# A change to a kernel

A Trainium2 kernel in Tile. Each change is traced through the code before it is run; then its result is given, and at the end why.

## The inputs

From the reference program:

~~~python
D_MODEL = 1024
BATCH = 1
SEQ = 1024
DEPTH = 1
CHUNK = 64
Q_BLOCK = 128
A_QK_DIM = 64
A_V_DIM = 2 * A_QK_DIM
A_HEADS = D_MODEL // 256
A_WIDTH = A_HEADS * A_V_DIM
B_HEAD_DIM = 64
B_HEADS = D_MODEL // 128
B_WIDTH = B_HEADS * B_HEAD_DIM
B_KV_RANK = D_MODEL // 8
IDX_HEADS = 8
IDX_DIM = 64
TOPK_MAX = 256
N_ALIBI_HEADS = A_HEADS + B_HEADS
IN_SPLITS = (
    A_HEADS * 2 * A_QK_DIM,
    A_HEADS * 2 * A_QK_DIM,
    A_WIDTH,
    B_WIDTH,
    B_KV_RANK,
    IDX_HEADS * IDX_DIM,
    IDX_DIM,
    IDX_HEADS,
    2 * D_MODEL,
)
IN_COLS = sum(IN_SPLITS)
N_GROUPS = 4
EXPERTS_PER_GROUP = 4
N_EXPERTS = N_GROUPS * EXPERTS_PER_GROUP
TOP_K_IN_GROUP = 2
D_FF_EXPERT = D_MODEL // 4
LN_EPS = 1e-5
RMS_EPS = 1e-5
DEEPNORM_ALPHA = (2.0 * DEPTH) ** 0.25
DEEPNORM_BETA = (8.0 * DEPTH) ** -0.25
kernel_name = "hybrid_diffattn_dsa_hmoe_block"
~~~

The reference program's inputs, by name, type and shape:

~~~text
x: float32 [1, 1024, 1024]
c: float32 [1, 1024]
ada_w: float32 [1, 1024, 6144]
ada_b: float32 [1, 6144]
w_in: float32 [1, 1024, 4808]
lambda_q1: float32 [1, 64]
lambda_k1: float32 [1, 64]
lambda_q2: float32 [1, 64]
lambda_k2: float32 [1, 64]
a_subln_g: float32 [1, 128]
kv_norm_g: float32 [1, 128]
w_uk: float32 [1, 128, 8, 64]
w_uv: float32 [1, 128, 8, 64]
w_a_proj: float32 [1, 512, 1024]
w_b_proj: float32 [1, 512, 1024]
w_o: float32 [1, 1024, 1024]
ln1_g: float32 [1, 1024]
ln1_b: float32 [1, 1024]
w_group: float32 [1, 1024, 4]
b_group: float32 [1, 4]
w_expert_router: float32 [1, 1024, 16]
b_expert_router: float32 [1, 16]
w_exp_gate: float32 [1, 16, 1024, 256]
w_exp_up: float32 [1, 16, 1024, 256]
w_exp_down: float32 [1, 16, 256, 1024]
ln2_g: float32 [1, 1024]
ln2_b: float32 [1, 1024]
~~~

## The kernel

This version passes the check below. Parts that the changes do not touch are left out, as marked.

~~~python
import math
from contextlib import ExitStack
import numpy as np
import concourse.bass as bass
import concourse.tile as tile
from concourse import mybir
from concourse.bass import ds
from concourse._compat import with_exitstack
FT = mybir.dt.float32
FR = mybir.dt.float32r
BF = mybir.dt.bfloat16
I32 = mybir.dt.int32
# ... lines 13 to 16 left out
OP = mybir.AluOpType
AX = mybir.AxisListType
PSUM = bass.MemoryType.PSUM
DRAM = bass.MemoryType.DRAM
T = 1024
D = 1024
KC = 8
# ... lines 24 to 30 left out
SL_A = [float(SLOPES[i]) for i in (0, 3, 6, 9)]
# ... lines 32 to 37 left out
MPACK_N = [1920, 1920, 384]
SLOTS = {"L": 16, "wr": 2, "wh": 2, "wl": 2, "X": 14, "P": 6, "b": 2}
HALVES = {"pt": 4, "sg": 4}
def run(*gens):
    for g in gens:
        for _ in g:
            pass
def chain(*gens):
    for g in gens:
        yield from g
def weave(*gens):
    live = [[0.0, n, g] for n, g in enumerate(gens)]
    while live:
        x = min(live)
        try:
            x[0] += next(x[2])
        except StopIteration:
            live.remove(x)
@with_exitstack
def block_kernel(ctx: ExitStack, tc, a, out, dbg=None):
    nc = tc.nc
    V, S, G, PE = nc.vector, nc.scalar, nc.gpsimd, nc.tensor
    dma = nc.sync.dma_start
    ET = mybir.EngineType
    cp = ctx.enter_context(tc.tile_pool(name="consts", bufs=1))
    sb = ctx.enter_context(tc.tile_pool(name="sb", bufs=1))
    ps = ctx.enter_context(tc.tile_pool(name="ps", bufs=1, space=PSUM))
    dr = ctx.enter_context(tc.tile_pool(name="dr", bufs=1, space=DRAM))
    def mark(n):
        if dbg:
            dbg(n)
    def s4(name, tag, shape=(128, 1024), dt=FT):
        return sb.tile(list(shape), dt, name=name, tag=tag, bufs=SLOTS[tag])
    def s2(name, tag, shape=(128, 512), dt=FT):
        return sb.tile(list(shape), dt, name=name, tag=tag, bufs=HALVES[tag])
# ... lines 73 to 85 left out
    def tiny(name, w=8, dt=FT, bufs=8, tag=None):
        return sb.tile([128, w], dt, name=name, tag=f"tiny{w}{tag or ''}", bufs=bufs)
    BANKS = {"mm": 2, "lg": 3, "tp": 2, "av": 1}
    def bank(name, tag, shape=(128, 512)):
        return ps.tile(list(shape), FT, name=name, tag=tag, bufs=BANKS[tag])
    def sub(o, i0, i1, e=V):
        e.tensor_tensor(o, i0, i1, op=OP.subtract)
    def copy(o, i, e=None):
        if e is None:
            S.activation(o, i, AF.Copy)
        else:
            e.tensor_copy(o, i)
# ... lines 98 to 101 left out
    def mm3(o, wh, wl, xh, xl, first, last):
        PE.matmul(o, wl, xh, start=first, stop=False)
        PE.matmul(o, wh, xl, start=False, stop=False)
        PE.matmul(o, wh, xh, start=False, stop=last)
# ... lines 106 to 112 left out
    G.iota(jp, pattern=[[1, 128]], base=0, channel_multiplier=-1)
    ident = cp.tile([128, 128], FT, name="ident")
    V.tensor_scalar(ident, jp, 0.0, None, op0=OP.is_equal)
    ident_bf = cp.tile([128, 128], BF, name="ident_bf")
    V.tensor_scalar(ident_bf, jp, 0.0, None, op0=OP.is_equal)
    tri = cp.tile([128, 128], BF, name="tri")
    V.tensor_scalar(tri, jp, 0.0, None, op0=OP.is_gt)
# ... lines 120 to 125 left out
    G.iota(iota_r, pattern=[[1, 128]], base=0, channel_multiplier=0, allow_small_or_imprecise_dtypes=True)
    dist = cp.tile([128, 1024], U16, name="dist")
    uh, ul = [None] * KC, [None] * KC
    def wload(src, n=1024, split=G):
        raw = s4("wraw", "wr")
        dma(raw[:, :n], src)
        h, l = s4("wh", "wh", dt=FR), s4("wl", "wl", dt=FR)
        copy(h[:, :n], raw[:, :n])
        sub(l[:, :n], raw[:, :n], h[:, :n], split)
        return h, l
    def proj(ch, use, split=G, w=None):
        h, l = w or wload(a["w_main"][ch], split=split)
        for half in range(2):
# ... lines 139 to 145 left out
    def split_psum(p, scale=None, n=128):
        h, l = s2("hl", "sg", dt=FR), s2("hl", "sg", dt=FR)
        if scale is None:
            copy(h[:n], p[:n])
            sub(l[:n], p[:n], h[:n])
        else:
            S.activation(h, p, AF.Copy, scale=scale)
            V.scalar_tensor_tensor(l, p, scale, h, op0=OP.mult, op1=OP.subtract)
        return h, l
    def spill(st, half, h, l, n=128):
        t = slice(half * 512, half * 512 + 512)
        dma(st[0, :n, t], h[:n].bitcast(FT))
        dma(st[1, :n, t], l[:n].bitcast(FT))
    def stage(name, n=128):
        return dr.tile([2, n, 1024], FT, name=name, tag=f"st_{name}", bufs=4)
    def stack(dst, st, off, outer):
        G.dma_start(dst, bass.AP(tensor=st.tensor, offset=st.offset + off, ap=[[outer, 2], [1024, 64], [1, 1024]]))
    def stack_q(dst, st):
        for s in range(2):
            stack(dst[s], st, s * 64 * 1024, 128 * 1024)
    def stack_k(hh, ll, st):
        for s in range(2):
            stack(hh[s], st, s * 64 * 1024, 0)
            stack(ll[s], st, (128 + s * 64) * 1024, 0)
# ... lines 170 to 188 left out
    def start_chunk(n, ch):
        src = a["w_ikw"] if ch is None else a["w_main"][ch]
        raw = s4("wraw", "wr")
# ... lines 192 to 195 left out
        sub(l[:, :nn], raw[:, :nn], h[:, :nn], G)
# ... lines 197 to 199 left out
    for n in range(3):
        tag = ("lg", "lg", "mm")[n]
        banks.append([bank("ps0", tag), bank("ps0", tag if n != 1 else "av")])
    def u_chunk(j):
        w = [s4("adaw", "X") for _ in range(2)]
        for i in range(2):
            dma(w[i], a["ada_a"][j, :, i * 1024:i * 1024 + 1024])
        xt = s4("xt", "X")
        dma(xt, a["xT"][:, j, :])
        acc = s2("mod", "pt")[:, 0:256]
        for k in range(KC):
# ... lines 211 to 215 left out
        p = bank("pmod", "tp", (128, 2))
# ... lines 217 to 220 left out
        h, l = s4("uh", "L", dt=FR), s4("ul", "L", dt=FR)
        V.tensor_scalar(xt, xt, modc[:, j, 1:2], modc[:, j, 0:1], op0=OP.mult, op1=OP.add)
        copy(h, xt)
        sub(l, xt, h, G)
        uh[j], ul[j] = h, l
    def u_mm(j, n):
        h, l, m = W0[n]
        c = slice(j * m, j * m + m)
        for half in range(2):
            t = slice(half * 512, half * 512 + 512)
            mm3(banks[n][half][:m], h[:, c], l[:, c], uh[j][:, t], ul[j][:, t], j == 0, j == KC - 1)
# ... lines 232 to 241 left out
    for j in range(3, KC):
# ... lines 243 to 248 left out
    for n in range(3):
        u_mm(KC - 1, n)
    dtmp = s4("dtmp", "X")
    G.iota(dtmp, pattern=[[1, 1024]], base=-896, channel_multiplier=-1, allow_small_or_imprecise_dtypes=True)
    S.activation(dist, dtmp, AF.Abs)
    for half in range(2):
        use_ikw(half, banks[0][half])
    ik = [s4("ik", "X", dt=FR) for _ in range(2)]
    stack(ik[0], ikst, 0, 0)
    stack(ik[1], ikst, 64 * 1024, 0)
    def iq_stacks(c):
        iq[2 * c], iq[2 * c + 1] = s4("iq", "X", dt=FR), s4("iq", "X", dt=FR)
        stack_q(iq[2 * c:2 * c + 2], iqst[c])
    for n in (1, 2):
        for half in range(2):
            h, l = split_psum(banks[n][half])
            spill(iqst[n - 1], half, h, l)
        iq_stacks(n - 1)
    mark("projections of the index queries")
    run(proj_hl(CH_IQ + 2, iqst[2], then=lambda: iq_stacks(2)), proj_hl(CH_IQ + 3, iqst[3], then=lambda: iq_stacks(3)))
    iw = cp.tile([128, 8, 8], FT, name="iw")
    p = bank("piw", "tp", (128, 64))
# ... lines 271 to 273 left out
    sc = [s4(f"sc{i}", "P") for i in range(5)]
    def scv(qb):
        i, o = PACK[qb]
        return sc[i][:, o:o + (qb + 1) * 128]
    def scores():
        for qb in range(2, NB):
            L = (qb + 1) * 128
            for c0 in range(0, L, 512):
                n = min(512, L - c0)
                acc = scv(qb)[:, c0:c0 + n]
                for h in range(8):
                    p = bank("psc", "lg")
                    q = iq[h][:, qb * 128:qb * 128 + 128]
                    PE.matmul(p[:, :n], q, ik[1][:, c0:c0 + n], start=True, stop=False)
                    PE.matmul(p[:, :n], q, ik[0][:, c0:c0 + n], start=False, stop=True)
                    r = s2("relu", "pt")
                    S.activation(r[:, :n], p[:, :n], AF.Relu)
                    w = iw[:, qb, h:h + 1]
                    if h == 0:
# ... lines 293 to 299 stand in the diff
        mark("top-k")
        hl = [s4(f"hl{i}", "X", (128, 2, 1024), U16) for i in range(5)]
        def part(qb, w):
            i, o = PACK[qb]
            return hl[i][:, w, o:o + (qb + 1) * 128]
        for i in range(5):
            n = PACK_N[i]
            m = s4("key", "X", dt=I32)
            V.tensor_scalar(m[:, :n], sc[i][:, :n].bitcast(I32), 31, 0x7FFFFFFF, op0=OP.arith_shift_right, op1=OP.bitwise_and)
            V.tensor_tensor(m[:, :n], m[:, :n], sc[i][:, :n].bitcast(I32), op=OP.bitwise_xor)
            mv = m[:, :n].bitcast(U16).rearrange("p (n two) -> p two n", two=2)
            copy(hl[i][:, 0, :n].bitcast(I16), mv[:, 1].bitcast(I16), V)
            copy(hl[i][:, 1, :n], mv[:, 0], V)
            yield 2.9 * n / 1024
        junk = s4("junk", "b", (128, 2048), BF)
        ones_row = junk[:, 1024:2048]
        V.memset(ones_row, 1.0)
        yield from search([7, 3, 2], [6, 5, 4], part, junk, ones_row)
    def search(*args):
        *groups, part, junk, ones_row = args
        NQ = 3
        def tk(name, dt=FT):
            return tiny(name, 4, dt=dt, tag="k", bufs=24)
        def count(gr, w, thr, signed):
            dst = tk("cnt")
            for i, qb in enumerate(gr):
                x = part(qb, w)
                if signed:
                    x = x.bitcast(I16)
                V.tensor_scalar(junk[:, :(qb + 1) * 128], x, thr[:, i:i + 1], None, op0=OP.is_ge, op1=OP.add,
                                accum_out=dst[:, i:i + 1])
            return dst[:, :NQ]
        def keep(x, dt=FT):
            t = cp.tile([128, 4], dt, name=x)
            return t[:, :NQ]
        thr, vhi, need, need2, tval = {}, {}, {}, {}, {}
        for g, gr in enumerate(groups):
            thr[g] = tk("thr")
            V.memset(thr[g], 0.0)
        for b in range(15, -1, -1):
            for g, gr in enumerate(groups):
# ... lines 341 to 344 left out
                yield 1.9
        for g, gr in enumerate(groups):
# ... lines 347 to 352 left out
            for i, qb in enumerate(gr):
                V.scalar_tensor_tensor(part(qb, 1), part(qb, 0).bitcast(I16), vhi[g][:, i:i + 1], part(qb, 1),
                                       op0=OP.is_equal, op1=OP.mult)
            yield 4.5
            thr[g] = tk("thr")
            V.memset(thr[g], 32768.0)
        for b in range(15, -1, -1):
            for g, gr in enumerate(groups):
# ... lines 361 to 366 left out
                yield 2.0
        for g, gr in enumerate(groups):
# ... lines 369 to 373 left out
            sub(need2[g], need[g], cnt)
# ... lines 375 to 383 left out
            yield 2.5
        for g, gr in enumerate(groups):
            for i, qb in enumerate(gr):
                L = (qb + 1) * 128
                t = tval[g][:, i:i + 1]
                eq = s2("eq", "pt", (128, 1024), BF)
                V.tensor_scalar(eq[:, :L], scv(qb), t, None, op0=OP.is_equal)
                cs = s4("cs", "b")
                V.tensor_tensor_scan(cs[:, :L], ones_row[:, :L], eq[:, :L], 0.0, OP.mult, OP.add)
                e2 = s2("e2", "pt", (128, 1024), BF)
                V.scalar_tensor_tensor(e2[:, :L], cs[:, :L], need2[g][:, i:i + 1], eq[:, :L], op0=OP.is_le, op1=OP.mult)
                V.scalar_tensor_tensor(eq[:, :L], scv(qb), t, e2[:, :L], op0=OP.is_gt, op1=OP.add)
                V.tensor_scalar(e2[:, :L], eq[:, :L], -1.0, -BIG, op0=OP.add, op1=OP.mult)
# ... lines 397 to 403 stand in the diff
        for j in range(n):
            PE.matmul(p[:, j:j + 1], src_sq[:, j * 128:j * 128 + 128], one_f[:, 1:2], start=True, stop=True)
        copy(dst, p, V)
    def kv():
# ... lines 408 to 413 stand in the diff
            sq = s2("cksq", "sg")
            S.activation(sq, ck[:, t], AF.Square)
            rms_cols(sq, ms[:, half * 4:half * 4 + 4])
        yield from proj(CH_KV, use)
        V.tensor_scalar(ms, ms, EPS, None, op0=OP.add)
        S.activation(ms, ms, AF.Sqrt)
        V.reciprocal(ms, ms)
        for half in range(2):
            t = slice(half * 512, half * 512 + 512)
            p = bank("pbc", "tp")
            for j in range(4):
# ... lines 425 to 433 stand in the diff
        for g in range(4):
            acc = s4("macc", "b")
            for k in range(KC):
                w = s4("adaw", "X")
                dma(w, a["ada_b"][g, k])
                if k == 0:
                    V.tensor_scalar(acc, w, cond[:, 0:1], None, op0=OP.mult)
                else:
                    V.scalar_tensor_tensor(acc, w, cond[:, k:k + 1], acc, op0=OP.mult, op1=OP.add)
                yield 0.0
            for q in range(2):
                p = bank("pmr", "av")
                PE.matmul(p[0:1], one_f[:, 0:1], acc[:, q * 512:q * 512 + 512], start=True, stop=True)
                br = s2("br", "sg")
                o = g * 1024 + q * 512
                dma(br[0:1], a["ada_brow"][0:1, o:o + 512])
                V.tensor_tensor(br[0:1], p[0:1], br[0:1], op=OP.add)
                dma(mod_d[0:1, o:o + 512], br[0:1])
    gates_d = dr.tile([16, 128, 1024], FT, name="gates_d")
    def gates():
        mark("gates")
        mr = mod_rows()
        for g in range(16):
            def use_g(half, p, g=g):
# ... lines 458 to 471 stand in the diff
    lp = lamt[:, 256:384]
    lt = cp.tile([128, 8], FT, name="lt")
    V.tensor_tensor(lp, lamt[:, 0:128], lamt[:, 128:256], op=OP.mult)
    V.reduce_sum(lt[:, 0:2], lp.rearrange("p (a b) -> p a b", a=2), axis=AX.X)
    S.activation(lt[:, 2:4], lt[:, 0:2], AF.Exp)
    nlam = cp.tile([128, 1], FT, name="nlam")
# ... lines 478 to 484 stand in the diff
        G.memset(t[0:64, 960:1024], BIG)
        return t
    def softmax_rows(q, hh, ll, bias, L, sel=None):
        P = s4("P", "P")
        mx = tiny("mx")
        for n_, c0 in enumerate(range(0, L, 512)):
            n = min(512, L - c0)
            p = bank("plg", "lg")
            PE.matmul(p[:, :n], q, ll[:, c0:c0 + n], start=True, stop=False)
            PE.matmul(p[:, :n], q, hh[:, c0:c0 + n], start=False, stop=sel is None)
            if sel is not None:
                PE.matmul(p[:, :n], ident_bf, sel[:, c0:c0 + n], start=False, stop=True)
            V.tensor_tensor_reduce(P[:, c0:c0 + n], p[:, :n], bias[:, c0:c0 + n], 1.0, mx[:, 5:6] if n_ else 3.0e38,
                                   OP.add, OP.min, mx[:, 0:1] if n_ or L <= 512 else mx[:, 5:6])
        S.activation(P[:, :L], P[:, :L], AF.Exp, bias=mx[:, 0:1], scale=-1.0, accum_out=mx[:, 1:2])
        return P, mx
    def transposed_pairs(Ps, i):
        for b0 in range(0, 2 * i + 2, 2):
            p = bank("ptr", "tp")
# ... lines 504 to 511 left out
            h, l = s2("pth", "pt", dt=FR), s2("ptl", "pt", dt=FR)
            copy(h[:, :n], p[:, :n])
            sub(l[:, :n], p[:, :n], h[:, :n])
            yield b0, 0, 256, h[:, 0:256], l[:, 0:256]
            if last:
                yield b0 + 1, 128, 128, h[:, 256:384], l[:, 256:384]
            else:
                yield b0 + 1, 0, 256, h[:, 256:512], l[:, 256:512]
    pend = []
    def pipelined(rows, tail):
        for i in range(4):
            Ps = []
            todo = pend.pop() if pend else iter(())
            for qb in (2 * i, 2 * i + 1):
                Ps.append(rows(qb))
                yield 0.5 + 0.28 * (qb + 1)
                for _ in range(2):
                    if next(todo, None):
                        yield 0.9
            for _ in todo:
                yield 0.9
            pend.append(tail(i, Ps))
    def flush():
        while pend:
# ... lines 536 to 541 stand in the diff
        q = [s4("aq", "X", dt=FR), s4("aq", "X", dt=FR)]
        vh, vl = s4("avh", "X", dt=FR), s4("avl", "X", dt=FR)
        hh, ll = [None, None], [None, None]
        for s in range(2):
            hh[s], ll[s] = s4("akh", "X", dt=FR), s4("akl", "X", dt=FR)
        stq, stk = stage("aq"), stage("ak")
        A[h] = (q, hh, ll, vh, vl)
        def use_v(half, p):
            vt = s2("vt", "sg")
            copy(vt, p)
            pv = bank("pvt", "tp")
            for j in range(4):
                PE.transpose(pv[:, j * 128:j * 128 + 128], vt[:, j * 128:j * 128 + 128], ident)
            t = slice(half * 512, half * 512 + 512)
            copy(vh[:, t], pv)
            sub(vl[:, t], pv, vh[:, t])
        yield from proj(CH_AV + h, use_v)
        yield from proj_hl(CH_AQ + h, stq, -0.125, then=lambda: stack_q(q, stq))
        yield from proj_hl(CH_AK + h, stk, then=lambda: stack_k(hh, ll, stk))
    def a_attend(h):
        mark("A attention")
        q, hh, ll, vh, vl = A.pop(h)
        bias = bias_tile(SL_A[h])
        def rows(qb):
            L = (qb + 1) * 128
            bv = bias[:, 896 - 128 * qb:1024]
            qs = slice(qb * 128, qb * 128 + 128)
            P0, m0 = softmax_rows(q[0][:, qs], hh[0], ll[0], bv, L)
            P1, m1 = softmax_rows(q[1][:, qs], hh[1], ll[1], bv, L)
            V.reciprocal(m0[:, 2:3], m0[:, 1:2])
            S.activation(P0[:, :L], P0[:, :L], AF.Copy, scale=m0[:, 2:3])
            V.reciprocal(m1[:, 2:3], m1[:, 1:2])
            V.tensor_tensor(m1[:, 3:4], m1[:, 2:3], nlam, op=OP.mult)
            V.scalar_tensor_tensor(P0[:, :L], P1[:, :L], m1[:, 3:4], P0[:, :L], op0=OP.mult, op1=OP.add)
            return P0
        def tail(i, Ps):
            y = bank("py", "av", (128, 256))
            last = 2 * i + 1
            for kb, c0, n, th, tl in transposed_pairs(Ps, i):
                if kb % 2 == 0 and kb:
                    yield True
                kv_ = slice(kb * 128, kb * 128 + 128)
                mm3(y[:, c0:c0 + n], vh[:, kv_], vl[:, kv_], th, tl, kb == 0, kb == last)
# ... lines 585 to 646 stand in the diff
            L = (qb + 1) * 128
            sel = None
# ... lines 649 to 659 stand in the diff
                    yield True
                st = v[kb // 4][:, kb % 4, s, :]
                PE.matmul(y[:, c0:c0 + n], st, tl, start=kb == 0, stop=False)
                PE.matmul(y[:, c0:c0 + n], st, th, start=False, stop=kb == last)
            tmp = sb.tile([128, 256], FT, name="yo", tag="yo", bufs=2)
            copy(tmp[s * 64:s * 64 + 64], y[64:128])
            V.tensor_tensor(yb[s * 64:s * 64 + 64, i * 256:i * 256 + 256], y[0:64], tmp[s * 64:s * 64 + 64], op=OP.add)
            yield True
# ... lines 668 to 676 stand in the diff
        for half in range(2):
            t = slice(half * 512, half * 512 + 512)
            p = bank("pbc", "tp")
            rr = s2("rr", "sg")
            r = rden[:, half * 4:half * 4 + 4, 2 * c:2 * c + 2].unsqueeze(3).to_broadcast([128, 4, 2, 64])
            copy(rr.rearrange("p (j s e) -> p j s e", j=4, s=2), r, G)
            for j in range(4):
                PE.transpose(p[:, j * 128:j * 128 + 128], rr[:, j * 128:j * 128 + 128], ident)
            V.tensor_tensor(yb[:, t], yb[:, t], p, op=OP.mult)
            copy(ybh[c][:, t], yb[:, t])
            sub(ybl[c][:, t], yb[:, t], ybh[c][:, t])
# ... lines 688 to 703 stand in the diff
        V.reciprocal(ms[:, 0], ms[:, 0])
        V.tensor_tensor(ms[:, 0], ms[:, 0], ms[:, 1], op=OP.mult)
        for h in range(4):
            oh, ol = s4("yah", "L", dt=FR), s4("yal", "L", dt=FR)
            yah.append(oh)
            yal.append(ol)
            for half in range(2):
                t = slice(half * 512, half * 512 + 512)
                y = s2("ya", "sg")
                dma(y, ya_d[h, :, t])
                p = bank("pbc", "tp")
                for j in range(4):
                    i = h * 8 + half * 4 + j
                    PE.transpose(p[:, j * 128:j * 128 + 128], ms[:, 0, i:i + 1].to_broadcast([128, 128]), ident)
                V.scalar_tensor_tensor(y, y, gsub, p, op0=OP.mult, op1=OP.mult)
# ... lines 719 to 758 stand in the diff
        tag = "b" if k == 0 else "P" if k < 3 else "L"
        raw = s4("wraw", "wr")
        dma(raw, a["w_o"][k])
        h_, l_ = s4("woh", tag, dt=FR), s4("wol", tag, dt=FR)
        copy(h_, raw)
        sub(l_, raw, h_)
        woh.append(h_)
        wol.append(l_)
    acc_d = dr.tile([1152, 1024], FT, name="acc_d")
    u2_d = dr.tile([1024, 1040], FT, name="u2_d")
    g1r = row(mod_d, 0, "L")
    gA, bA = row(a["rows"], 0, "L"), row(a["rows"], 1024, "L")
    gU, bU = row(mod_d, 2048, "L"), row(mod_d, 1024, "L")
    G.tensor_scalar(gU, gU, 1.0, None, op0=OP.add)
    tmp = s4("tmp", "L")
    V.tensor_tensor(tmp, bA, gU, op=OP.mult)
    V.tensor_tensor(bU, bU, tmp, op=OP.add)
    V.tensor_tensor(gU, gU, gA, op=OP.mult)
    G.tensor_scalar(gA, gA, ALPHA, None, op0=OP.mult)
    G.tensor_scalar(bA, bA, ALPHA, None, op0=OP.mult)
    wr = cp.tile([128, 8, 20], FT, name="wr")
    dma(wr, a["w_r"])
    brr = cp.tile([128, 20], FT, name="brr")
    dma(brr, a["b_r"][0:1, :].to_broadcast([128, 20]))
    rl = cp.tile([128, NB, 20], FT, name="rl")
    def norm_stats(r):
        st = tiny("bn", 12, bufs=4)
# ... lines 786 to 790 left out
        S.activation(mv[:, 3:4], mv[:, 2:3], AF.Sqrt)
        V.reciprocal(mv[:, 4:5], mv[:, 3:4])
        return mv
    def out_mm(tb, f, k, p):
        half, tt = tb // 4, (tb % 4) * 128
        fs = slice(f * 512, f * 512 + 512)
        mm3(p, mxh[half][k // 2][:, k % 2, tt:tt + 128], mxl[half][k // 2][:, k % 2, tt:tt + 128],
            woh[k][:, fs], wol[k][:, fs], k == 0, k == KC - 1)
    rt_ = {}
    def out_evac(tb, f, p):
        fs = slice(f * 512, f * 512 + 512)
        if f == 0:
            xr = s4("xr", "wr")
            dma(xr, a["x"][tb * 128:tb * 128 + 128, :])
            rt_[tb] = (xr, s4("r", ("wh", "wl")[tb % 2]))
        xr, r = rt_[tb]
        V.tensor_tensor(r[:, fs], p, g1r[:, fs], op=OP.mult)
    def out_norm(tb):
        xr, r = rt_[tb]
        V.scalar_tensor_tensor(r, xr, ALPHA, r, op0=OP.mult, op1=OP.add)
        mv = norm_stats(r)
        V.tensor_scalar(r, r, mv[:, 0:1], mv[:, 4:5], op0=OP.subtract, op1=OP.mult)
        V.tensor_tensor(xr, r, gA, op=OP.mult)
        V.tensor_tensor(r, r, gU, op=OP.mult)
        if tb < NB - 1:
            G.tensor_tensor(r, r, bU, op=OP.add)
        else:
            V.tensor_tensor(r, r, bU, op=OP.add)
        G.tensor_tensor(xr, xr, bA, op=OP.add)
        dma(u2_d[tb * 128:tb * 128 + 128, 0:1024], r)
        dma(acc_d[tb * 128:tb * 128 + 128, :], xr)
    def router(tb):
        xr, r = rt_.pop(tb)
        p2 = bank("prl", "av", (128, 20))
        for hf in range(2):
            ut = s2("ut", "pt")
            p = bank("put", "tp")
# ... lines 828 to 831 left out
            for k in range(4):
                PE.matmul(p2, ut[:, k * 128:k * 128 + 128], wr[:, hf * 4 + k, :], start=hf + k == 0, stop=hf * 4 + k == KC - 1)
        V.tensor_tensor(rl[:, tb, :], p2, brr, op=OP.add)
    zt = s2("zt", "sg")
    G.memset(zt, 0.0)
    for f in range(2):
        dma(acc_d[1024:1152, f * 512:f * 512 + 512], zt)
    pb = {(tb, f): bank("po", "mm" if tb == 0 else "lg") for tb in range(2) for f in range(2)}
    for k in range(KC):
# ... lines 841 to 847 left out
    for tb in range(2, NB):
        for f in range(2):
            p = bank("po", "mm")
            for k in range(KC):
# ... lines 852 to 860 left out
    mark("routing")
    rt, big, E = carve("X", ((16, NB, 4), FT), ((NB, 4, 4), FT), ((3, NB, 16), FT))
    E = [E[:, k] for k in range(3)]
    comb, Eb, base, idv = carve("X", ((NB, 16), FT), ((18, 16), BF), ((NB, 16), FT), ((2, 128), FT))
# ... lines 865 to 868 left out
    desc4 = cp.tile([128, NB, 4], FT, name="desc4")
    G.iota(desc4, pattern=[[0, NB], [-1, 4]], base=4, channel_multiplier=0, allow_small_or_imprecise_dtypes=True)
    r1 = cp.tile([128, 12, NB], FT, name="r1")
    def first_max(x, oh, mx, tmp):
        V.reduce_max(mx, x, axis=AX.X)
        V.tensor_tensor(oh, x, b4(mx), op=OP.is_equal)
        V.tensor_tensor(oh, oh, desc4, op=OP.mult)
        V.reduce_max(tmp, oh, axis=AX.X)
        V.tensor_tensor(oh, oh, b4(tmp), op=OP.is_equal)
# ... lines 878 to 881 left out
    S.activation(rv(1), rv(1), AF.Exp)
    V.reduce_sum(r1[:, 2], rv(1), axis=AX.X)
    V.reciprocal(r1[:, 2], r1[:, 2])
    V.tensor_tensor(big, el, rv(0).unsqueeze(3).to_broadcast([128, NB, 4, 4]), op=OP.mult)
    V.reduce_sum(rv(2), big.rearrange("p b g e -> p b e g"), axis=AX.X)
    first_max(rv(2), rv(3), r1[:, 3], r1[:, 1])
    V.scalar_tensor_tensor(rv(4), rv(3), -3.0e38, rv(2), op0=OP.mult, op1=OP.add)
    first_max(rv(4), rv(5), r1[:, 4], r1[:, 1])
    V.tensor_tensor(r1[:, 5], r1[:, 4], r1[:, 3], op=OP.subtract)
    S.activation(r1[:, 5], r1[:, 5], AF.Exp)
# ... lines 892 to 900 left out
    V.tensor_tensor(comb, comb, E[2], op=OP.add)
    dma(u2_d.rearrange("(b p) c -> p b c", p=128)[:, :, 1024:1040], comb)
    V.memset(Eb, 0.0)
    V.tensor_tensor(Eb[:, 8:16], E[0], E[1], op=OP.add)
    pfx = bank("pfx", "mm", (128, NB + 1, 16))
# ... lines 906 to 908 left out
    G.iota(base, pattern=[[0, NB], [1024, 16]], base=0, channel_multiplier=0, allow_small_or_imprecise_dtypes=True)
    V.tensor_tensor(base, pfx[:, 0:8, :], base, op=OP.add)
    cnt16 = cp.tile([128, 16], FT, name="cnt16")
    copy(cnt16, pfx[:, 8, :], V)
    tok = cp.tile([128, NB], FT, name="tok")
    G.iota(tok, pattern=[[128, NB]], base=1, channel_multiplier=1, allow_small_or_imprecise_dtypes=True)
    colr = cp.tile([128, 2, NB], FT, name="colr")
    remr = cp.tile([128, 2, NB], FT, name="remr")
    for k in range(2):
        V.tensor_tensor(E[k], E[k], base, op=OP.mult)
        V.reduce_sum(r1[:, 9 + k], E[k], axis=AX.X)
    posi = cp.tile([128, 2, NB], I32, name="posi")
    posj = cp.tile([128, 2, NB], I32, name="posj")
    copy(posi, r1[:, 9:11], V)
    V.tensor_scalar(posj, posi, 7, None, op0=OP.logical_shift_right)
    V.tensor_scalar(posi, posi, 127, None, op0=OP.bitwise_and)
    copy(colr, posj, V)
    copy(remr, posi, V)
    pidx = bank("pidx", "lg", (128, 128))
# ... lines 928 to 935 stand in the diff
            n_ += 1
    pcol = cp.tile([128, 1], FT, name="pcol")
    G.iota(pcol, pattern=[[0, 1]], base=1025, channel_multiplier=1, allow_small_or_imprecise_dtypes=True)
    idxg = cp.tile([128, 128], U32, name="idxg")
    idxs = cp.tile([128, 128], U32, name="idxs")
    V.tensor_scalar(idv[:, 0], pidx, -1.0, 0.0, op0=OP.add, op1=OP.max)
    copy(idxg, idv[:, 0], V)
    V.tensor_scalar(idv[:, 1], pidx, 0.0, pcol, op0=OP.is_equal, op1=OP.mult)
    V.scalar_tensor_tensor(idv[:, 1], pidx, -1.0, idv[:, 1], op0=OP.add, op1=OP.add)
    copy(idxs, idv[:, 1], V)
    mark("experts")
    g2r = row(mod_d, 3072, "b")
    cj, sel16, ocol, obf, flb = carve("X", ((8,), FT), ((16,), FT), ((16,), FT), ((16,), BF), ((2,), BF))
    lsti = cp.tile([128, 40], I32, name="lsti")
    pj, qj = carve("X", ((2,), I32), ((2,), I32))
    G.iota(pj[:, 0:1], pattern=[[0, 1]], base=0, channel_multiplier=1)
# ... lines 952 to 956 left out
    V.tensor_tensor(sel16, sel16, cnt16, op=OP.mult)
    V.reduce_sum(cj[:, 2:3], sel16, axis=AX.X)
# ... lines 959 to 963 left out
    pov = bank("pov", "av", (128, 20))
# ... lines 965 to 973 left out
    def load_expert(src, tag):
        wh, wl = [], []
        for q in range(6):
            raw = s4("eraw", "P")
            dma(raw, src(q))
            h_, l_ = s4("ewh", tag, dt=FR), s4("ewl", tag, dt=FR)
            copy(h_, raw)
            sub(l_, raw, h_)
            wh.append(h_)
            wl.append(l_)
        return wh, wl
    def gather(ig):
        xg = s4("xg", "L", (128, 1040))
        G.indirect_dma_start(out=xg, out_offset=None, in_=u2_d, in_offset=bass.IndirectOffsetOnAxis(ap=ig, axis=0))
        return xg
    def transpose_x(xg):
        xh, xl = s4("xh", "wh", dt=FR), s4("xl", "wl", dt=FR)
        for hf in range(2):
            p = bank("pxt", "tp")
            for k in range(4):
                PE.transpose(p[:, k * 128:k * 128 + 128], xg[:, (hf * 4 + k) * 128:(hf * 4 + k) * 128 + 128], ident)
            t = slice(hf * 512, hf * 512 + 512)
            copy(xh[:, t], p)
            sub(xl[:, t], p, xh[:, t])
        return xh, xl
    def gate_up(w, x):
        (wh, wl), (xh, xl) = w, x
        p = bank("pgu", "lg")
        for k in range(KC):
            ws = slice((k % 2) * 512, (k % 2) * 512 + 512)
            mm3(p, xh[:, k * 128:k * 128 + 128], xl[:, k * 128:k * 128 + 128], wh[k // 2][:, ws], wl[k // 2][:, ws],
                k == 0, k == KC - 1)
        sg = s2("sg", "sg", (128, 256))
        S.activation(sg, p[:, 0:256], AF.Silu)
        V.tensor_tensor(sg, sg, p[:, 256:512], op=OP.mult)
        return sg
    def hidden(sg):
        p = bank("pht", "av", (128, 256))
        for k in range(2):
            PE.transpose(p[:, k * 128:k * 128 + 128], sg[:, k * 128:k * 128 + 128], ident)
        hh, hl_ = s2("hh", "pt", (128, 256), FR), s2("hl", "pt", (128, 256), FR)
        copy(hh, p)
        sub(hl_, p, hh)
        return hh, hl_
    def down(w, h, wcol, isc):
        (wh, wl), (hh, hl_) = w, h
        ot = s4("ot", "wr")
        for f in range(2):
            p = bank("pdn", "mm")
            fs = slice(f * 512, f * 512 + 512)
            for k in range(2):
                hs = slice(k * 128, k * 128 + 128)
                mm3(p, hh[:, hs], hl_[:, hs], wh[4 + k][:, fs], wl[4 + k][:, fs], k == 0, k == 1)
            V.scalar_tensor_tensor(ot[:, fs], p, wcol, g2r[:, fs], op0=OP.mult, op1=OP.mult)
        G.indirect_dma_start(out=acc_d, out_offset=bass.IndirectOffsetOnAxis(ap=isc, axis=0), in_=ot, in_offset=None,
# ... lines 1029 to 1080 left out
    lg = row(a["rows"], 2048, "P")
# ... lines 1082 to 1087 left out
        V.tensor_tensor(r, r, lg, op=OP.mult)
        G.tensor_tensor(r, r, lb, op=OP.add)
# ... lines 1090 to 1134 left out
~~~

## The check

Each version is built for the chip and then run in the instruction-level simulator with its race detector on. The run must end, and the outputs must be finite and agree with the reference within bounds. A version can fail by a data race, a semaphore race, a deadlock, NaN or inf, wrong values, a read of memory that it has not written, or a refusal by the build. The simulator fills memory that was never written with NaN and refuses most reads of bytes that still belong to an earlier tile. Tile gives a tile its slot at its first write; tiles of one tag take their slots in the order in which the code first writes them, while other ready work may be reordered; a deadlock over slots is found when the kernel is built.

## Change 1, to the kernel above

~~~diff
--- before.py
+++ after.py
@@ -293,7 +293,7 @@
                         V.tensor_scalar(acc, r[:, :n], w, 0.0, op0=OP.mult, op1=OP.add)
                     else:
                         V.scalar_tensor_tensor(acc, r[:, :n], w, acc, op0=OP.mult, op1=OP.add)
-                    yield n / 512 * 0.17
+                    yield n / 512 * 0.6
             V.memset(scv(qb)[0:64, L - 64:L], -3.0e38)
     mask_d = dr.tile([3, 128, 2048], BF, name="mask_d")
     def topk():
@@ -397,7 +397,7 @@
                 j, o = MPACK[qb]
                 G.dma_start(mask_d[j, :, o:o + L], e2[:, :L])
                 yield L / 1024 * 4.7
-    ckst = stage("ck")
+    ck2 = []
     def rms_cols(src_sq, dst):
         n = src_sq.shape[1] // 128
         p = bank("prms", "tp", (128, n))
@@ -408,6 +408,8 @@
         mark("latent")
         ms = cp.tile([128, 8], FT, name="ckms")
         ck = s4("ck", "X")
+        ckh, ckl = s4("ckh", "X", dt=FR), s4("ckl", "X", dt=FR)
+        ck2.extend((ckh, ckl))
         def use(half, p):
             t = slice(half * 512, half * 512 + 512)
             copy(ck[:, t], p)
@@ -425,9 +427,43 @@
                 b = half * 4 + j
                 PE.transpose(p[:, j * 128:j * 128 + 128], ms[:, b:b + 1].to_broadcast([128, 128]), ident)
             V.scalar_tensor_tensor(ck[:, t], ck[:, t], gkv, p, op0=OP.mult, op1=OP.mult)
-            h, l = split_psum(ck[:, t])
-            spill(ckst, half, h, l)
+            copy(ckh[:, t], ck[:, t])
+            sub(ckl[:, t], ck[:, t], ckh[:, t])
         yield 2.0
+    bv_d = dr.tile([4, 2, 128, 1024], FT, name="bv_d")
+    bk_d = [stage("bk") for _ in range(4)]
+    def b_keys():
+        mark("B keys")
+        uw = []
+        for n in ("w_uk", "w_uv"):
+            t = s4(n, "X", (128, 2, 512), FR)
+            raw = s2(n, "sg")
+            dma(raw, a[n])
+            copy(t[:, 0], raw)
+            sub(t[:, 1], raw, t[:, 0])
+            uw.append(t)
+        uk, uv = uw
+        ckh, ckl = ck2
+        for c in range(4):
+            cs = slice(c * 128, c * 128 + 128)
+            for half in range(2):
+                t = slice(half * 512, half * 512 + 512)
+                p = bank("pbk", "mm")
+                mm3(p, uk[:, 0, cs], uk[:, 1, cs], ckh[:, t], ckl[:, t], True, True)
+                h_, l_ = split_psum(p)
+                spill(bk_d[c], half, h_, l_)
+                yield 0.7
+                p = bank("pbv", "mm", (128, 4, 128))
+                for k in range(4):
+                    kc = slice((half * 4 + k) * 128, (half * 4 + k) * 128 + 128)
+                    mm3(p[:, k], ckh[:, kc], ckl[:, kc], uv[:, 0, cs], uv[:, 1, cs], True, True)
+                for q in range(2):
+                    v = s2("bvs", "sg", (128, 2, 2, 128), FR)
+                    pr = p[:, 2 * q:2 * q + 2].rearrange("p k (h e) -> p k h e", h=2)
+                    copy(v[:, :, :, 0:64], pr)
+                    sub(v[:, :, :, 64:128], pr, v[:, :, :, 0:64])
+                    dma(bv_d[c, half, :, q * 512:q * 512 + 512], v.rearrange("p a b c -> p (a b c)").bitcast(FT))
+                yield 1.3
     mod_d = dr.tile([1, 4096], FT, name="mod_d")
     def mod_rows():
         mark("mod rows")
@@ -458,14 +494,14 @@
                 o = s2("gt", "sg")
                 S.activation(o, p, AF.Sigmoid)
                 dma(gates_d[g, :, half * 512:half * 512 + 512], o)
-                for _ in range(2):
+                for _ in range(4):
                     next(mr, None)
             yield from proj(CH_G + g, use_g)
         yield from mr
     bq_d = [stage("bq") for _ in range(4)]
-    def b_queries():
+    def b_queries(cs):
         mark("bq")
-        for c in range(4):
+        for c in cs:
             yield from proj_hl(CH_BQ + c, bq_d[c], -0.125)
     lamt = s2("lamt", "sg")
     dma(lamt[:, 0:256], a["lam"][0:1, :].to_broadcast([128, 256]))
@@ -478,7 +514,7 @@
     sub(lt[:, 4:5], lt[:, 2:3], lt[:, 3:4])
     V.tensor_scalar(nlam, lt[:, 4:5], LAM_INIT, -1.0, op0=OP.add, op1=OP.mult)
     mark("scores")
-    weave(chain(scores(), topk()), chain(kv(), gates(), b_queries()))
+    weave(chain(scores(), (1.4 * y for y in topk())), chain(kv(), gates(), b_queries((0, 1)), b_keys()))
     def bias_tile(slope):
         t = s4("bias", "b")
         S.activation(t, dist, AF.Copy, scale=slope)
@@ -536,6 +572,8 @@
             for _ in pend.pop():
                 yield 0.9
     ya_d = dr.tile([4, 128, 1024], FT, name="ya_d")
+    yams = cp.tile([128, 2, 32], FT, name="yams")
+    done = set()
     A = {}
     def a_project(h):
         mark("A projections")
@@ -585,62 +623,39 @@
             yo = sb.tile([128, 256], FT, name="yo", tag="yo", bufs=2)
             copy(yo, y)
             dma(ya_d[h, :, i * 256:i * 256 + 256], yo)
+            sq = sb.tile([128, 256], FT, name="yq", tag="yo", bufs=2)
+            S.activation(sq, yo, AF.Square)
+            V.tensor_scalar(sq, sq, 3.0e38, None, op0=OP.min)
+            rms_cols(sq, yams[:, 0, h * 8 + 2 * i:h * 8 + 2 * i + 2])
+            done.add((h, i))
             yield True
         return pipelined(rows, tail)
-    ck, uw = [], {}
-    def b_weights():
-        mark("B weights")
-        for n, tag in (("w_uk", "wr"), ("w_uv", "wl")):
-            t = uw[n] = s4(n, tag, (128, 2, 512), FR)
-            raw = s2(n, "sg")
-            dma(raw, a[n])
-            copy(t[:, 0], raw)
-            sub(t[:, 1], raw, t[:, 0])
-        for i in range(2):
-            ck.append(s4("ck", "X", dt=FR))
-            G.dma_start(ck[i], ckst[i])
-        yield 1.0
-    B = {}
+    B, bvt = {}, {}
     msk = []
     def load_masks():
-        for j, tag in ((0, "wh"), (1, "wh"), (2, "wl")):
-            t = s4("mask", tag, (128, 2048), BF)
+        for j, tag in ((0, "wh"), (1, "wh"), (2, "")):
+            if tag:
+                t = s4("mask", tag, (128, 2048), BF)
+            else:
+                t = sb.tile([128, MPACK_N[j]], BF, name="mask2", tag="oh", bufs=3)
             dma(t[:, :MPACK_N[j]], mask_d[j, :, :MPACK_N[j]])
             msk.append(t)
-    def b_project(c):
-        mark("B projections")
-        cs = slice(c * 128, c * 128 + 128)
-        (ckh, ckl), uk, uv = ck, uw["w_uk"], uw["w_uv"]
-        q = [s4("bq", "X", dt=FR), s4("bq", "X", dt=FR)]
-        v = [s4("bv", "X", (128, 4, 2, 128), FR) for _ in range(2)]
-        hh, ll = [None, None], [None, None]
-        for s in range(2):
-            hh[s], ll[s] = s4("bkh", "X", dt=FR), s4("bkl", "X", dt=FR)
-        B[c] = (q, hh, ll, v)
-        stack_q(q, bq_d[c])
-        for half in range(2):
-            p = bank("pbv", "mm", (128, 4, 128))
-            for k in range(4):
-                kc = slice((half * 4 + k) * 128, (half * 4 + k) * 128 + 128)
-                mm3(p[:, k], ckh[:, kc], ckl[:, kc], uv[:, 0, cs], uv[:, 1, cs], True, True)
-            pr = p.rearrange("p k (h e) -> p k h e", h=2)
-            copy(v[half][:, :, :, 0:64], pr)
-            sub(v[half][:, :, :, 64:128], pr, v[half][:, :, :, 0:64])
-            yield 1.3
-        stk = stage("bk")
-        for half in range(2):
-            t = slice(half * 512, half * 512 + 512)
-            p = bank("pbk", "mm")
-            mm3(p, uk[:, 0, cs], uk[:, 1, cs], ckh[:, t], ckl[:, t], True, True)
-            h_, l_ = split_psum(p)
-            spill(stk, half, h_, l_)
-            yield 0.7
-        stack_k(hh, ll, stk)
+    def b_load(c, s):
+        if s == 0:
+            bvt[c] = [s4("bv", "X", (128, 4, 2, 128), FR) for _ in range(2)]
+            for half in range(2):
+                G.dma_start(bvt[c][half].rearrange("p a b c -> p (a b c)"), bv_d[c, half])
+        q, hh, ll = [s4("bqkk"[:2] + n, "X", dt=FR) for n in "qhl"]
+        B[c, s] = q, hh, ll
+        stack(q, bq_d[c], s * 64 * 1024, 128 * 1024)
+        stack(hh, bk_d[c], s * 64 * 1024, 0)
+        stack(ll, bk_d[c], (128 + s * 64) * 1024, 0)
     rden = cp.tile([128, NB, 8], FT, name="rden")
     ybh, ybl = [None] * 4, [None] * 4
     def b_attend(c, s, yb):
         mark("B attention")
-        q, hh, ll, v = B[c]
+        q, hh, ll = B.pop((c, s))
+        v = bvt[c]
         hd = 2 * c + s
         bias = bias_tile(SL_B[hd])
         def rows(qb):
@@ -649,11 +664,11 @@
             if qb >= 2:
                 j, o = MPACK[qb]
                 sel = msk[j][:, o:o + L]
-            P, m = softmax_rows(q[s][:, qb * 128:qb * 128 + 128], hh[s], ll[s], bias[:, 896 - 128 * qb:1024], L, sel)
+            P, m = softmax_rows(q[:, qb * 128:qb * 128 + 128], hh, ll, bias[:, 896 - 128 * qb:1024], L, sel)
             V.reciprocal(rden[:, qb, hd:hd + 1], m[:, 1:2])
             return P
         def tail(i, Ps):
-            y = bank("pyb", "mm", (128, 256))
+            y = bank("pyb", "av", (128, 256))
             last = 2 * i + 1
             for kb, c0, n, th, tl in transposed_pairs(Ps, i):
                 if kb % 2 == 0 and kb:
@@ -668,9 +683,13 @@
             if s == 1 and i == 3:
                 b_scale(c, yb)
         return pipelined(rows, tail)
-    def b_attend2(c):
-        yb = s4("yb", "P")
-        for s in range(2):
+    heads = [(c, s) for c in range(4) for s in range(2)]
+    def b_main():
+        for n, (c, s) in enumerate(heads):
+            if s == 0:
+                yb = s4("yb", "P")
+            if n + 1 < len(heads):
+                b_load(*heads[n + 1])
             yield from b_attend(c, s, yb)
     def b_scale(c, yb):
         ybh[c], ybl[c] = s4("ybh", "L", dt=FR), s4("ybl", "L", dt=FR)
@@ -688,16 +707,9 @@
     yah, yal = [], []
     def a_norm():
         mark("A norm")
-        ms = cp.tile([128, 2, 32], FT, name="yams")
-        for h in range(4):
-            for half in range(2):
-                t = slice(half * 512, half * 512 + 512)
-                y = s2("ya", "sg")
-                dma(y, ya_d[h, :, t])
-                S.activation(y, y, AF.Square)
-                V.tensor_scalar(y, y, 3.0e38, None, op0=OP.min)
-                rms_cols(y, ms[:, 0, h * 8 + half * 4:h * 8 + half * 4 + 4])
-                yield 1.0
+        ms = yams
+        while (3, 3) not in done:
+            yield 1.0
         V.tensor_scalar(ms[:, 1], ms[:, 0], 2.27e36, 1.0 - LAM_INIT, op0=OP.is_lt, op1=OP.mult)
         V.tensor_scalar(ms[:, 0], ms[:, 0], EPS, None, op0=OP.add)
         S.activation(ms[:, 0], ms[:, 0], AF.Sqrt)
@@ -719,40 +731,57 @@
                 copy(oh[:, t], y)
                 sub(ol[:, t], y, oh[:, t])
                 yield 1.5
+    def merge_a():
+        mark("merge A")
+        for c in range(KC):
+            raw = s4("wraw", "wr")[:, 0:512]
+            w = s4("wab", "wl", (128, 2, 512), FR)
+            dma(raw, a["w_ab"][c, :, 0:512])
+            copy(w[:, 0], raw)
+            sub(w[:, 1], raw, w[:, 0], G)
+            for half in range(2):
+                t = slice(half * 512, half * 512 + 512)
+                g = s2("gate", "sg")
+                dma(g, gates_d[c, :, t])
+                p = bank("pab", "mm")
+                for k in range(4):
+                    cs = slice(k * 128, k * 128 + 128)
+                    mm3(p, w[:, 0, cs], w[:, 1, cs], yah[k][:, t], yal[k][:, t], k == 0, k == 3)
+                V.tensor_tensor(g, p, g, op=OP.mult)
+                dma(gates_d[c, :, t], g)
+                yield 9.0
     run(a_project(0))
     for h in range(3):
         weave(a_attend(h), a_project(h + 1))
     load_masks()
-    weave(a_attend(3), chain(b_weights(), b_project(0)))
-    run(flush())
-    for c in range(4):
-        side = [b_project(c + 1)] if c < 3 else []
-        if c == 1:
-            side.append(a_norm())
-        weave(b_attend2(c), chain(*side))
+    b_load(0, 0)
+    weave(a_attend(3), b_queries((2, 3)))
+    weave(b_main(), chain(a_norm(), merge_a()))
     run(flush())
     mark("merge")
     def mixed(name):
         return [[s4(name, "X" if half == 0 or k < 3 else "P", (128, 2, 512), FR) for k in range(4)] for half in range(2)]
     mxh, mxl = mixed("mxh"), mixed("mxl")
     for c in range(KC):
-        wh, wl = wload(a["w_ab"][c], split=V)
+        raw = s4("wraw", "wr")[:, 0:512]
+        w = s4("wab", "wl", (128, 2, 512), FR)
+        dma(raw, a["w_ab"][c, :, 512:1024])
+        copy(w[:, 0], raw)
+        sub(w[:, 1], raw, w[:, 0], G)
         for half in range(2):
             t = slice(half * 512, half * 512 + 512)
-            part_ = []
-            for b, (xh, xl) in enumerate(((yah, yal), (ybh, ybl))):
-                g = s2("gate", "sg")
-                dma(g, gates_d[b * 8 + c, :, t])
-                p = bank("pab", "mm")
-                for k in range(4):
-                    cs = slice((b * 4 + k) * 128, (b * 4 + k) * 128 + 128)
-                    mm3(p, wh[:, cs], wl[:, cs], xh[k][:, t], xl[k][:, t], k == 0, k == 3)
-                V.tensor_tensor(g, p, g, op=OP.mult)
-                part_.append(g)
-            G.tensor_tensor(part_[0], part_[0], part_[1], op=OP.add)
+            ga, g = s2("gate", "sg"), s2("gate", "sg")
+            dma(ga, gates_d[c, :, t])
+            dma(g, gates_d[8 + c, :, t])
+            p = bank("pab", "mm")
+            for k in range(4):
+                cs = slice(k * 128, k * 128 + 128)
+                mm3(p, w[:, 0, cs], w[:, 1, cs], ybh[k][:, t], ybl[k][:, t], k == 0, k == 3)
+            V.tensor_tensor(g, p, g, op=OP.mult)
+            V.tensor_tensor(g, g, ga, op=OP.add)
             h_ = mxh[half][c // 2][:, c % 2, :]
-            copy(h_, part_[0])
-            sub(mxl[half][c // 2][:, c % 2, :], part_[0], h_)
+            copy(h_, g)
+            sub(mxl[half][c // 2][:, c % 2, :], g, h_)
     mark("w_o")
     woh, wol = [], []
     for k in range(KC):
@@ -928,8 +957,8 @@
     n_ = 0
     for k in range(2):
         for b in range(NB):
-            A_ = sb.tile([128, 128], FR, name="ohA", tag="ohA", bufs=2)
-            B_ = sb.tile([128, 128], FR, name="ohB", tag="ohB", bufs=2)
+            A_ = sb.tile([128, 128], FR, name="ohA", tag="oh", bufs=3)
+            B_ = sb.tile([128, 128], FR, name="ohB", tag="oh", bufs=3)
             V.tensor_scalar(A_, iota_r, remr[:, k, b:b + 1], None, op0=OP.is_equal)
             V.tensor_scalar(B_, iota_r, colr[:, k, b:b + 1], tok[:, b:b + 1], op0=OP.is_equal, op1=OP.mult)
             PE.matmul(pidx, A_, B_, start=n_ == 0, stop=n_ == 15)
~~~

### Trace

1. Hunks in order.
 - `scores` yield weight changes from 0.17 to 0.6: code order of the weave only.
 - `ckst = stage("ck")` becomes the list `ck2`; `kv` writes `ckh`, `ckl` on tag X (14 slots).
 - New `bv_d`, `bk_d` in DRAM and `b_keys`: X tiles `w_uk`, `w_uv`, sg tiles, mm banks.
 - `gates` advances `mod_rows` four times per half (tag b, bank av).
 - `b_queries(cs)` is split into (0, 1) and (2, 3); the first weave gains `b_keys` and a 1.4 factor.
 - `yams`, `done`; the A tail squares `yo` into `yq` (tag yo, 2 slots) and calls `rms_cols` (bank tp).
 - `b_weights` and `b_project` go; `load_masks` puts mask 2 on tag "oh"; `b_load` fills X tiles.
 - `b_attend` takes per-head q, hh, ll; `pyb` moves from mm to av; `b_main` replaces `b_attend2`.
 - `a_norm` waits on `done`; `merge_a` is new; the merge reads only the B half of `w_ab`.
 - The last weaves are reordered; `ohA` and `ohB` share tag "oh", 3 slots.

2. X slots in the first weave. `iq` holds 8 and `ik` 2; `ck`, `ckh`, `ckl` bring 13 and one `adaw` 14. `hl` is first written after the last `scores` trip, so by then the ten index tiles have had their last read. Afterwards: 5 `hl`, 1 `key`, 2 latent tiles, `uk` and `uv`, which is 10, plus possibly an `adaw`. Fourteen suffice.

3. Who writes the latent before `b_keys`? `copy(ckh[:, t], ck[:, t])` and `sub(ckl[:, t], ...)` run for both halves in `kv`. `ck2.extend` executes in the same generator, ahead of `b_keys` in the chain. `ckh, ckl = ck2` then sees two elements.

4. Value layout. For c=0, half=0, q=0, `p[:, 0:2]` becomes [128, 2, 2, 64], stored in columns 0:64 and 64:128 of a (128, 2, 2, 128) tile, 512 elements, into `bv_d[0, 0, :, 0:512]`. With q=1 the range is 512:1024. The reload in `b_load` fills (128, 4, 2, 128), 1024 elements, in the same k, h, e order. For kb=5, `v[1][:, 1, s, :]` selects token block 5. The float32 to float32r load counts as a cast, which the Trainium skill's page on DMA ties to GpSimd, and `G.dma_start` issues it.
 Four groups share the `pbv` bank, each with start=True. The skill's PSUM page says that the first-matmul flag clears bits over the bank, not data; each group ends before the next starts, so finished columns survive.

5. Tag b: does `cs` meet a live `macc` beside `junk`? `scores` now weighs 4224/512 × 8 × 0.6 = 39.6, and 32 search steps of 1.9 × 1.4 add about 85 before the second bit search. `mod_rows` has 32 yields and gets 8 steps per gate, so it ends early in the fifth gate. The cost of a `proj` trip is in left-out lines, but the new rate only advances `macc` within the gates.

6. The A tail. `yo` is first written, then `sq`: two slots of tag yo, each finished inside the tail. `sq` has 256 columns, so `rms_cols` makes n=2 and fills `yams[:, 0, h*8+2*i : h*8+2*i+2]`. The last, h=3 and i=3, writes 30:32. All 32 columns are written before `(3, 3)` is in `done`. That last tail sits in `pend` after the A weave and is drained by the first `pipelined` trip of `b_main`, while `a_norm` yields 1.0 each time, so the Python loop ends.

7. Bank av has one slot. `pipelined` exhausts `todo` before it appends the next tail, so `py` and `pyb` never overlap in code order. `merge_a` uses mm, which `pyb` has left.

8. Now the masks against the moved projections. The order at the end is:
 `load_masks()`
 `b_load(0, 0)`
 `weave(a_attend(3), b_queries((2, 3)))`
 `weave(b_main(), chain(a_norm(), merge_a()))`.
 `load_masks` takes `(0, "wh"), (1, "wh")` and writes both with `dma(t[:, :MPACK_N[j]], ...)`. `SLOTS` gives "wh" 2, so both slots are then held by masks.
 `b_queries` calls `proj_hl(CH_BQ + c, bq_d[c], -0.125)`. The body of `proj_hl` is in left-out lines; it takes a channel index as `proj` does, and this call passes no weights. `proj` opens with `h, l = w or wload(a["w_main"][ch], split=split)`, and `wload` has `s4("wh", "wh", dt=FR)`. Question: can that weight tile get a slot?

9. Trace the release. Earlier "wh" tiles, from `a_project(3)`, finish and give their two slots to the masks, because first writes of one tag follow code order. The next "wh" tile is the weight of chunk c=2. It needs mask 0 or mask 1 released, which needs that mask's last read.
 The reads are `sel = msk[j][:, o:o + L]` in `rows` of `b_attend`. `MPACK_N` of 1920, 1920, 384 adds up to 33 × 128, the six blocks qb=2..7. Each 1920 mask therefore serves some blocks of every head, up to (3, 1).
 Head (2, 0) loads its queries by `stack(q, bq_d[c], ...)` with c=2, and `bq_d[2]` is written only by `b_queries((2, 3))`. Hence: weight tile c=2 waits for a mask; the mask waits for heads (2, 0) to (3, 1); those wait for `bq_d[2]` and `bq_d[3]`; these wait for the weight tile. The cycle is closed.

10. Could reordering rescue it? Taking the weight ahead of the masks would break the first-write order within the tag. No engine choice alters it, since the shortage is of slots. The old order avoided it: all four query chunks were projected in the first weave, and the work beside `a_attend(3)` was `b_weights` and `b_project`, whose printed lines take "wr", "wl" and X, never "wh".

11. The rest, briefly. Mask 2 is 384 × 2 = 768 bytes; tag "oh" holds 3 × 768 = 2304 bytes where `ohA` and `ohB` took 4 × 512 = 2048, a small growth. B's X tiles: two heads of 3 plus two chunks of 2 value tiles give 10, below 14. `merge_a` rewrites `gates_d[c]` after reading the same half into `g`, and the late merge reads it back as `ga`, with B gates at `8 + c`. L: `yah`, `yal`, `ybh`, `ybl` total 16, and every projection reading `uh`, `ul` precedes them in code.

12. Weighing. Steps 2 to 7 and 11 show no wrong data or unwritten read. Step 9 is a dependency cycle over the two "wh" slots, independent of schedule, and slot cycles surface at the build, before any simulated instruction. The one reservation is the unseen body of `proj_hl`, which would have to bypass `wload`. The forecast is a deadlock found when the kernel is built.

Verdict before the run: it deadlocks (chance of passing: 6 in 100).

### Result

The version deadlocked.

~~~text
DeadlockException: Deadlock detected!
Tile wraw_6333 (needed by I-6335, InstDMACopy from kernel.py::739) is waiting for a slot of tag 'wr' of pool 'sb' (bufs=2); all of that tag's slots are held by wraw_5548, wraw_5795.
Tile wh_5550 (needed by I-5552, InstActivation from kernel.py::95) is waiting for a slot of tag 'wh' (without tag= or offset=, a tile's tag is its name) of pool 'sb' (bufs=2); all of that tag's slots are held by mask_5510, mask_5512.
Tile plg_6285 (needed by I-6286, InstMatmult from kernel.py::529) is waiting for a slot of tag 'lg' of pool 'ps' (bufs=3); all of that tag's slots are held by plg_6189, plg_6210, plg_6215.
Tile bias_6719 (needed by I-6720, InstActivation from kernel.py::520) is waiting for a slot of tag 'b' of pool 'sb' (bufs=2); all of that tag's slots are held by bias_6046, bias_6421.
Tile bqh_6714 (needed by I-6717, InstDMACopy from kernel.py::162) is waiting for a slot of tag 'X' of pool 'sb' (bufs=14); all of that tag's slots are held by bqh_5521, bqh_6041, bqh_6416, bql_5522, bql_6042, bql_6417, bqq_5520, bqq_6040, bqq_6415, bqq_6713, bv_5516, bv_5517, bv_6411, bv_6412.
Tile ptr_6172 (needed by I-6173, InstMatmult from kernel.py::546) is waiting for a slot of tag 'tp' of pool 'ps' (bufs=2); all of that tag's slots are held by pbc_6144, pbc_6163.
If the tiles on a line above must be live at the same time, raise bufs= for their tag or give some of them another tag.
  line 1160, in kernel: with tile.TileContext(nc, schedule_with_timeline_sim=True) as tc:
~~~

## Why change 1 failed

Another version passed the same check. Against the failing version:

~~~diff
--- before.py
+++ after.py
@@ -753,9 +753,9 @@
     run(a_project(0))
     for h in range(3):
         weave(a_attend(h), a_project(h + 1))
-    load_masks()
     b_load(0, 0)
     weave(a_attend(3), b_queries((2, 3)))
+    load_masks()
     weave(b_main(), chain(a_norm(), merge_a()))
     run(flush())
     mark("merge")
~~~

`load_masks()` runs before `weave(a_attend(3), b_queries((2, 3)))` and puts masks 0 and 1 on tag "wh", which `SLOTS` gives 2 slots. The message shows both held by `mask_5510` and `mask_5512`, while `wh_5550`, needed by an InstActivation, waits. That instruction fits `copy(h[:, :n], raw[:, :n])` in `wload`; that it is the weight of chunk c=2 of `b_queries` is likely, since `proj_hl` is left out.

First writes of one tag follow code order, so the weight cannot go ahead of the masks. A mask is released only after its last `sel` read, and each of the two serves query blocks of every B head. Heads from (2, 0) on load `bq_d[2]` and `bq_d[3]`, which only the blocked projections write. That closes the cycle. The waits on "wr", "lg", "b", "X" and "tp" are likely consequences: raw tiles stay held and later heads pile up.

The repair moves `load_masks()` behind that weave, so the projections' "wh" tiles are first written and released before the masks take the slots. It removes the cycle. The deciding rule, slots by first write in code order within a tag, is stated with the check; the message confirms the holders.

On a chip. The build stops while the instructions are being ordered, so no program exists and nothing reaches a chip.

The trace in hindsight. Steps 8 and 9 decided it, and the message's "wh" line names the same two holders and waiter. Step 2 stands: 5 `hl`, 1 `key`, `ckh`, `ckl`, `uk`, `uv` is 10. Step 11's 10 stands as the count of B tiles that must be live at once in code order, and the repair passed with the same tiles and slots. The message lists ten `bq` tiles (three heads and one tile of a fourth) and four `bv` tiles, all 14 slots; this pile-up is likely a consequence of the deadlock. Steps 5 and 8 rested on left-out lines, the cost in `proj` and the body of `proj_hl`; the result supports the latter.

To carry over. When a projection is moved beside long-lived tiles that borrow its weight tag, check whether those tiles are first written earlier in code and whether their last readers need that projection's result.
